# A change to a kernel

A Trainium2 kernel in raw Bass. Each change is traced through the code before it is run; then its result is given, and at the end why.

## The inputs

From the reference program:

~~~python
D_MODEL = 1024
BATCH = 1
SEQ = 128
DEPTH = 2
DEC_BATCH = 1
DEC_SEQ = 256
PAST_LEN = 128
GRID_W = 64
N_BRANCH = 4
BRANCH_W = D_MODEL // 4
POOL_GROUPS = 4
POOL_GC = BRANCH_W // POOL_GROUPS
POOL_WINDOWS = (2, 4, 8, 16)
DA_HEADS = 4
DA_HD = BRANCH_W // DA_HEADS
DA_D = DA_HD // 2
FT_GROUPS = 4
FT_GC = BRANCH_W // FT_GROUPS
MLA_HEADS = 4
MLA_NOPE = 64
MLA_ROPE = 32
MLA_V = 64
MLA_QK = MLA_NOPE + MLA_ROPE
Q_LORA = 192
KV_LORA = 128
FFN_HIDDEN = 2816
CONV_W = 3
ROPE_BASE = 10000.0
EPS = 1e-6
Q_BLOCK = 128
GATE_COLS = N_BRANCH * D_MODEL
POOL_COLS = BRANCH_W
DA_COLS = 3 * DA_HEADS * DA_HD
FT_COLS = BRANCH_W
MLA_COLS = Q_LORA + KV_LORA + MLA_ROPE
IN_COLS = GATE_COLS + POOL_COLS + DA_COLS + FT_COLS + MLA_COLS
IN_SPLITS = [GATE_COLS, GATE_COLS + POOL_COLS, GATE_COLS + POOL_COLS + DA_COLS,
             GATE_COLS + POOL_COLS + DA_COLS + FT_COLS]
kernel_name = 'hybrid_diffusion_prefix_trunk_step'
~~~

The reference program's inputs, by name, type and shape:

~~~text
x_prompt: float32 [1, 128, 1024]
x_sample: float32 [1, 256, 1024]
c: float32 [1, 1024]
c_ctx: float32 [1024]
cache_diff_k: float32 [1, 2, 128, 4, 64]
cache_diff_v: float32 [1, 2, 128, 4, 64]
cache_mla_ckv: float32 [1, 2, 128, 128]
cache_mla_krope: float32 [1, 2, 128, 32]
w_ada: float32 [2, 1024, 6144]
b_ada: float32 [2, 6144]
g_norm1: float32 [2, 1024]
g_norm2: float32 [2, 1024]
w_in: float32 [2, 1024, 5728]
pool_w: float32 [2, 4, 64, 64]
pool_scale: float32 [2, 256]
diff_qnorm: float32 [2, 32]
diff_knorm: float32 [2, 32]
diff_lambda: float32 [2, 4, 32]
diff_subln: float32 [2, 64]
mla_qa_norm: float32 [2, 192]
w_uq: float32 [2, 192, 384]
mla_kv_norm: float32 [2, 128]
w_ukv: float32 [2, 128, 512]
mla_qnorm: float32 [2, 96]
mla_knorm: float32 [2, 96]
w_branch: float32 [2, 4, 256, 1024]
w_out: float32 [2, 1024, 1024]
w_up: float32 [2, 1024, 5632]
conv_w: float32 [2, 3, 5632]
conv_b: float32 [2, 5632]
w_down: float32 [2, 2816, 1024]
~~~

## The kernel

This version passes the check below. Parts that the changes do not touch are left out, as marked.

~~~python
import math
from contextlib import ExitStack
import concourse.bass as bass
from concourse import mybir
F32 = mybir.dt.float32
F32R = mybir.dt.float32r
ACT = mybir.ActivationFunctionType
ALU = mybir.AluOpType
AX = mybir.AxisListType.X
P = 128
D = 1024
KD = D // P
DEPTH = 2
CTX, LAT, PAST = 128, 256, 128
L0 = CTX
TOK = CTX + LAT
GRID_W = 64
HEADS = 4
HD = 64
DAD = 32
QKW = 96
NOPE, ROPE, VW = 64, 32, 64
QL, KVL = 192, 128
FFN = 2816
FB = FFN // P
EPS = 1e-6
WINDOWS = (2, 4, 8, 16)
UNIT = KD * P
SLOTS = 4
U_MIX, U_GATE, U_BR, U_OUT, U_UP, U_DN = 13, 32, 8, 8, 2 * FB, 3 * KD
# ... lines 31 to 35 left out
UNITS = D0 + U_DN
SKIP = 7
ADA = 48
HEAD = 16
START_ADA = 6
WARM = 11
CHUNK = (1, 0, 2, 3, 4, 5)
ADA_ORDER = ([(0, q, k) for q in range(6) for k in range(KD)]
# ... lines 44 to 47 left out
ADA_AT = {unit: c for c, unit in enumerate(ADA_ORDER)}
ATTN_ADA = (HEAD + KD, 72)
MIX_ADA = (7, 9, 10, 11)
NORM_ADA = (40, 88)
UP_ADA, DOWN_ADA, HOLE_ADA = 48, 56, 64
RING = [*range(16, 40), *range(48, 64), *range(72, 88)]
ADA_STEP = ([0] * 12 + [2, 2, 2, 2, 0, 0, 2, 0, 2, 0, 2, 2],) * 2
ADA_TAIL = (0, 0)
MOD_STEP = {17: 3}
STRIP = 32
PREP_GATES = 8
SCORE_BANK = (2, 3, 6, 7)
UQ_BANK, UK_BANK = (3, 2, 6, 7), (2, 6, 7, 4)
FOURIER_BANK, POOL_BANK = (5, 2, 6), (3, 7)
STEPS = 24
MIX = ["xa0", "xa1", "q0", "q1", "k0", "k1", "xc0", "xc1", "v0", "v1", "cq", "ckv", "cqr"]
PJ = {n: i for i, n in enumerate(("xa0", "xa1", "xc0", "xc1", "q0", "q1", "k0", "k1", "cq", "ckv", "cqr"))}
SPLIT_ORDER = (0, 1, 4, 5, 2, 3, 6, 7)
SQUARES = 5
BRANCH = [(d, n) for d in range(2) for n in range(3)] + [(0, 3), (1, 3)] + [(d, n) for d in range(2, KD) for n in range(4)]
BRANCH_BANK = [(0, 1, 3, 6, 2, 4, 5)[use % 7] for use in range(len(BRANCH))]
OUT_BANK = (2, 5, 4, 0)
SUM_BANK = (4, 3)
GATED = 4
MERGED_AT = [BRANCH.index((d, 3)) + 1 for d in range(KD)]
HEAD_PARAMS = 8 + 8 + ADA
# ... lines 74 to 81 left out
PW = _n
SQUARED = ("q0", "q1", "k0", "k1", "cq", "ckv", "cqr")
CCOL = {n: (i * P, (i + 1) * P) for i, n in enumerate(("ones", "ident", "ones32", "ones64"))}
CCOL["dft"] = (4 * P, 6 * P)
CCOL["cos"] = (6 * P, 8 * P)
CCOL["sin"] = (8 * P, 10 * P)
CCOL["spread"] = (10 * P, 11 * P)
CW = 11 * P
ROTATE = [j ^ 8 for j in range(32)]
TP_C, TP_L = 0, 4 * CTX
TF_C = TP_L + 4 * 2 * LAT
TF_L = TF_C + 2 * CTX
TW = TF_L + 2 * 2 * LAT
HC = 2 * PAST + HEADS * HD + PAST + PAST
def mod_bank(layer, q):
    return (6, 0) if (layer, q) == (1, 2) else (7, 2 * P * (q % 2))
def score_bank(i, m):
    return SCORE_BANK[2 * (i % 2) + m] if i < 12 else SCORE_BANK[0]
def half(h):
    return slice(h % 2 * NOPE, h % 2 * NOPE + NOPE)
class Links:
    def __init__(self, eng, sem):
        self.eng, self.sem, self.n = eng, sem, 0
    def __call__(self, ins):
        self.n += 1
        return ins.then_inc(self.sem, 1)
    def wait(self, but=0):
        self.eng.wait_ge(self.sem, self.n - but)
def program(nc, stream, start_w, ada_w, start_ada, params, caches, consts, time_consts, x_in, cond,
            y_out, k_out, v_out, ckv_out, krope_out):
    ctx = ExitStack()
    with ctx:
        def tile(name, width, offset, dt=F32, parts=P):
            offset = -(-offset // 32) * 32
            return nc.alloc_sbuf_tensor_at(name, [parts, width], dt, offset=offset), offset + 4 * width
        def sem(name):
            return ctx.enter_context(nc.semaphore(name))
        def blocks(t, width=TOK):
            return t[:, :].rearrange("p (k t) -> p k t", t=width)
# ... lines 121 to 142 left out
        sc2_t, o = tile("scale2", 2 * KD, o)
        cond_t, o = tile("cond", 2 * KD, o)
        conds_t, o = tile("cond_silu", STRIP * KD, o)
        condx_t, o = tile("cond_raw", 2 * KD, o)
        sm, o = tile("small", 24, o)
        top = o
        gate_a, o = tile("gates_a", PREP_GATES * TOK, top)
        tail = o
        tc, o = tile("time_consts", TW, tail)
        rs_at = -(-o // 32) * 32
        rs_t, o = tile("rstd", 4 * (TOK + PAST), o)
        z_t, o = tile("pool_z", 3 * 2 * P, o)
        fa_t, o = tile("fourier_a", 3 * 4 * P, o)
        prep_end = o
        gate_b, o = tile("gates_b", (U_GATE - PREP_GATES) * TOK, tail)
        o = max(o, prep_end)
        first_at = o
        br_t, o = tile("branch", 8 * TOK, o)
        val_at = o
# ... lines 162 to 206 left out
        mhi, mlo, br, pj = blocks(mhi_t), blocks(mlo_t), blocks(br_t), blocks(pj_t)
# ... lines 208 to 218 left out
        branch_bank = [BRANCH_BANK[BRANCH.index((d, n))] for d in range(KD) for n in range(4)]
        ftmp = ft_t[:, :].rearrange("p (a n t) -> p a n t", a=2, n=4)
        gates = [blocks(gate_a)[:, g] if g < PREP_GATES else blocks(gate_b)[:, g - PREP_GATES]
                 for g in range(U_GATE)]
        rs = blocks(rs_t, TOK + PAST)
        exps = wide_t[:, 4 * TOK:4 * TOK + 4 * 384].rearrange("p (a m k) -> p a m k", a=2, m=2)
        pts = (pt_t[:, :], pj_t[:, PJ["cq"] * TOK:PJ["cq"] * TOK + 3 * P])
        pt = [t.rearrange("p (k q) -> p k q", q=P) for t in pts]
        rsn = rs_t[:, 0:TOK]
        zz, fa = blocks(z_t, 2 * P), blocks(fa_t, 4 * P)
        wb = [(whi[s][:, :].rearrange("p (k m) -> p k m", m=P), wlo[s][:, :].rearrange("p (k m) -> p k m", m=P))
              for s in range(SLOTS)]
        wv = [(whi[s][:, :].rearrange("p (k m) -> p k m", m=2 * P), wlo[s][:, :].rearrange("p (k m) -> p k m", m=2 * P))
              for s in range(SLOTS)]
        small = sm[:, :]
        EPSC, NEGLAM, GSUB = small[:, 0:1], small[:, 1:2], small[:, 2:3]
        def pc(name, a=0, b=None, p0=0, p1=P):
            lo, hi = PCOL[name]
            return par[p0:p1, lo + a:(hi if b is None else lo + b)]
        def cc(name, p0=0, p1=P, a=0, b=None):
            lo, hi = CCOL[name]
            return cn[p0:p1, lo + a:(hi if b is None else lo + b)]
        def strip(g):
            return slice(32 * g, 32 * g + 32)
        def head_sums():
            return cn[:, CCOL["ones32"][0]:CCOL["ones32"][1]:4]
        def head_spread(g):
            return cn[strip(g), CCOL["spread"][0]:CCOL["spread"][1]]
        def row_spread(g):
            return cn[strip(g), CCOL["ident"][0] + 32 * g:CCOL["ident"][0] + 32 * g + 1].to_broadcast([32, QKW])
        bank = [ctx.enter_context(nc.psum_tensor(f"bank{i}", [P, 512], F32)) for i in range(8)]
        RANGES = ((0, CTX, 0), (L0, TOK, 1))
        TILES = (0, L0, L0 + P)
# ... lines 252 to 273 left out
        lam_prod, lam_exp = sem("lam_prod_ready"), sem("lam_exp")
        psq, pss, prs = sem("prep_sq"), sem("prep_ss"), sem("prep_rstd")
        da_normed, ckv_normed, da_roped = sem("da_normed"), sem("ckv_normed"), sem("da_roped")
        uq_done, uq_out, uqsq, uqss, uqrs, uq_normed = (
            sem(n) for n in ("uq_done", "uq_out", "uq_sq", "uq_ss", "uq_rstd", "uq_normed"))
        da_spread, uq_spread, uk_spread = sem("da_spread"), sem("uq_spread"), sem("uk_spread")
        uk_done, uk_out, kr_copied, uksq, ukss, ukrs, uk_normed = (
            sem(n) for n in ("uk_done", "uk_out", "kr_copied", "uk_sq", "uk_ss", "uk_rstd", "uk_normed"))
        vm_done, vm_out, mla_roped = sem("vm_done"), sem("vm_out"), sem("mla_roped")
        tm1_done, tm1_out, tm2_done, tm2_out = sem("tm1_done"), sem("tm1_out"), sem("tm2_done"), sem("tm2_out")
        scores_done, nm_ready, exp_done, probs_ready, turned, turned_out, av_done, av_out = (
            sem(n) for n in ("scores_done", "negmax_ready", "exp_done", "probs_ready", "turned", "turned_out",
                             "av_done", "av_out"))
        subsq, subss, subrs, sub_out = sem("sub_sq"), sem("sub_ss"), sem("sub_rstd"), sem("sub_out")
        br_hi, br_lo = sem("branch_hi"), sem("branch_lo")
        br_done, gated_ready, merged_ready, mrg_hi, mrg_lo = (
            sem(n) for n in ("branch_done", "gated_ready", "merged_ready", "merged_hi", "merged_lo"))
        x1_ready, x2_ready = sem("x1_ready"), sem("x2_ready")
        tap1, conv_g, conv_v, mlp_tanh, mlp_full, mlp_hi, mlp_lo = (
            sem(n) for n in ("tap1", "conv_gate", "conv_val", "mlp_tanh", "mlp_full", "mlp_hi", "mlp_lo"))
        FROM = 1
        block = ctx.enter_context(nc.Block())
        @block.sync
        def _(sp):
            def load_ada(n):
                c = RING[n]
                sp.wait_ge(ada_done, max(RING[n - 2] + 1, HEAD) if n >= 2 else HEAD)
                sp.dma_start(ada[n % 2][:, :], ada_w[c - HEAD:c - HEAD + 1, :, :].rearrange("a p n -> (a p) n")).then_inc(ada_loaded[n % 2], 16)
            def load_norm_ada(l, n):
                c = NORM_ADA[l] + n
                sp.dma_start(norm_ada[n][:, :], ada_w[c - HEAD:c - HEAD + 1, :, :].rearrange("a p n -> (a p) n")
                             ).then_inc(norm_ada_loaded[n // 4], 16)
            def load_hole_ada(n):
                c = HOLE_ADA + n
                sp.dma_start(heada[:, n], ada_w[c - HEAD:c - HEAD + 1, :, :].rearrange("a p n -> (a p) n")
                             ).then_inc(hole_ada_loaded[n // 4], 16)
# ... lines 310 to 324 left out
            for l in range(DEPTH):
                def load_unit(u, i=0):
                    n = l * UNITS + i * SLOTS + u - SKIP
                    if n >= SLOTS:
                        sp.wait_ge(unit_done, FROM + SKIP + n - SLOTS + 1)
                    sp.dma_start(raw[n % SLOTS][:, :],
                                 stream[n:n + 1, :, :].rearrange("a p n -> (a p) n")
                                 ).then_inc(raw_loaded[n % SLOTS], 16)
                def load_params(c0, c1, done):
                    sp.dma_start(par[:, c0:c1], params[l:l + 1, :, c0:c1].rearrange("a p n -> (a p) n")).then_inc(done, 16)
# ... lines 335 to 345 left out
                if l == 0:
                    sp.wait_ge(unit_done, FROM + SKIP)
                sp.dma_start(tc[:, :], time_consts).then_inc(tc_loaded, 16)
                first_step = G0 + PREP_GATES
# ... lines 350 to 405 left out
        def _(pool):
            nc.gpsimd.memset(small[:, 0:1], EPS).then_inc(eps_ready, 1)
            own = Links(pool, pool_own)
            for l in range(DEPTH):
                def sum_squares(n):
                    at = (l * 2 + n - 1) * SQUARES
                    pool.wait_ge(sq_ready, at + 2)
                    own(nc.gpsimd.tensor_tensor(wide[:, 0:2, :], wide[:, 0:2, :], wide[:, 2:4, :], ALU.add))
                    pool.wait_ge(sq_ready, at + 3)
                    own(nc.gpsimd.tensor_tensor(wide[:, 4, :], wide[:, 4, :], wide[:, 5, :], ALU.add))
                    own.wait(1)
                    own(nc.gpsimd.tensor_tensor(wide[:, 0, :], wide[:, 0, :], wide[:, 1, :], ALU.add))
                    own.wait()
                    nc.gpsimd.tensor_tensor(wide[:, 0, :], wide[:, 0, :], wide[:, 4, :], ALU.add).then_inc(sq_summed, 1)
                if l > 0:
                    sum_squares(0)
                pool.wait_ge(da_normed, l * 4 + 4)
                pool.wait_ge(mix_out, (l + 1) * U_MIX)
                pool.dma_start(k_out[l:l + 1, :, :].rearrange("a p n -> (a p) n").rearrange("p (b t) -> p b t", t=CTX),
                               pj[:, PJ["k0"]:PJ["k1"] + 1, 0:CTX]).then_inc(stored, 16)
                pool.dma_start(v_out[l:l + 1, :, :].rearrange("a p n -> (a p) n"), val[:, 0, :]).then_inc(stored, 16)
                pool.dma_start(krope_out[l:l + 1, :, :].rearrange("a p n -> (a p) n"),
                               pj[NOPE:QKW, PJ["cqr"], 0:CTX]).then_inc(stored, 16)
                pool.wait_ge(ckv_normed, l + 1)
                pool.dma_start(ckv_out[l:l + 1, :, :].rearrange("a p n -> (a p) n"),
                               pj[:, PJ["ckv"], 0:CTX]).then_inc(stored, 16)
                pool.wait_ge(stored, l * 64 + 64)
                for d in range(KD):
                    g = gated[d % GATED]
                    pool.wait_ge(gated_ready, FROM + l * KD * 4 + MERGED_AT[d])
                    if d >= 4:
                        pool.wait_ge(mrg_lo, l * KD + d - 3)
                    own(nc.gpsimd.tensor_tensor(g[:, 0:2, :], g[:, 0:2, :], g[:, 2:4, :], ALU.add))
                    own.wait()
                    nc.gpsimd.tensor_tensor(msum[:, d % 4, :], g[:, 0, :], g[:, 1, :], ALU.add).then_inc(merged_ready, 1)
                sum_squares(1)
        @block.scalar
        def _(act):
            def A(out, in_, func, **kw):
                return nc.scalar.activation(out, in_, func, **kw)
            def logs():
                nc.scalar.preload_act_table_set("natural_log_exp_and_others")
            def tanhs():
                nc.scalar.preload_act_table_set("exp_and_others")
# ... lines 450 to 453 left out
            def square(k, n=2):
                A(wide[:, k:k + n, :], x[:, k:k + n, :], ACT.Square).then_inc(sq_ready, 1)
# ... lines 456 to 459 left out
            for l in range(DEPTH):
                def split(u, i=0):
                    n = l * UNITS + i * SLOTS + u - SKIP
                    s = n % SLOTS
                    act.wait_ge(raw_loaded[s], 16 * (n // SLOTS + 1))
                    if n >= SLOTS:
                        act.wait_ge(unit_done, FROM + SKIP + n - SLOTS + 1)
                    A(whi[s][:, :], raw[s][:, :], ACT.Copy).then_inc(hi_ready, 1)
                def rstds(items, after={}):
                    for i in range(len(items) + 1):
                        if i < len(items):
                            out, ss, width, ready, (semaphore, count) = items[i]
                            act.wait_ge(semaphore, count)
                            own(A(out, ss, ACT.Ln, scale=1.0 / width, bias=EPSC[0:out.shape[0]]))
                        if i >= 1:
                            out, ready = items[i - 1][0], items[i - 1][3]
                            own.wait(1 if i < len(items) else 0)
                            A(out, out, ACT.Exp, scale=-0.5).then_inc(ready, 1)
                        if i in after:
                            after[i]()
# ... lines 480 to 495 left out
                def start_high(j):
                    act.wait_ge(start_w_loaded[j], 16)
                    A(start_hi[j][:, :], start_raw[j][:, :], ACT.Copy).then_inc(start_w_hi, 1)
                norm(0)
                if l == 0:
                    for u in range(SKIP, SKIP + 3):
                        split(u)
                for u in range(U_MIX):
# ... lines 504 to 512 left out
                    if name in PJ:
                        rows = QKW if name == "cqr" else P
                        b = u if u < (3 if l else SKIP) else u % 2
                        A(pj[0:rows, PJ[name], :], bank[b][0:rows, 0:TOK], ACT.Copy).then_inc(mix_out, 1)
                    elif name == "v0":
                        A(val[:, 0:2, :], bank[u % 2][:, :].rearrange("p (t c) -> p t c", t=2), ACT.Copy).then_inc(mix_out, 1)
                    else:
                        A(val[:, 2, :], bank[u % 2][:, 0:2 * P], ACT.Copy).then_inc(mix_out, 1)
                    if name in SQUARED:
                        i, rows = SQUARED.index(name), NOPE if name == "cqr" else P
                        act.wait_ge(mix_out, l * U_MIX + u + 1)
                        A(wide[0:rows, i, :], pj[0:rows, PJ[name], :], ACT.Square).then_inc(psq, 1)
                def gate(g):
                    u = G0 + g
                    act.wait_ge(unit_done, FROM + l * UNITS + u + 1)
                    if g < PREP_GATES:
                        A(gates[g], bank[u % 2][:, 0:TOK], ACT.Copy).then_inc(gate_ready, 1)
                    else:
                        A(gates[g], bank[u % 2][:, 0:TOK], ACT.Tanh, scale=0.5).then_inc(gate_ready, 1)
# ... lines 532 to 536 left out
                for h in range(HEADS):
# ... lines 538 to 540 left out
                    act.wait_ge(uq_done, l * HEADS + h + 1)
                    A(qm[0:QKW, h, :], bank[4 + h][0:QKW, 0:TOK], ACT.Copy).then_inc(uq_out, 1)
                act.wait_ge(uq_out, (l + 1) * HEADS)
                A(wide[0:QKW, 0:4, :], qm[0:QKW, :, :], ACT.Square).then_inc(uqsq, 1)
                act.wait_ge(tm1_done, l * 5 + 1)
                A(zz[:, 0:2, :], bank[2][:, :].rearrange("p (t c) -> p t c", t=2), ACT.Copy).then_inc(tm1_out, 1)
                act.wait_ge(tm1_done, l * 5 + 2)
                A(zz[:, 2, :], bank[3][:, 0:2 * P], ACT.Copy).then_inc(tm1_out, 1)
                gate(2)
                split(G0 + 5)
                rstds([(rs_t[:, TOK:2 * TOK], bank[4][:, 0:TOK], QKW, uqrs, (uqss, l + 1))])
                act.wait_ge(vm_done, l * 2 + 1)
                A(vm[:, 0:2, :], bank[3][:, :].rearrange("p (t c) -> p t c", t=2), ACT.Copy).then_inc(vm_out, 1)
                act.wait_ge(uk_out, l * 5 + 1)
                act.wait_ge(kr_copied, (l + 1) * 2)
# ... lines 556 to 564 left out
                act.wait_ge(vm_done, l * 2 + 2)
                A(vm[:, 2:4, :], bank[3][:, :].rearrange("p (t c) -> p t c", t=2), ACT.Copy).then_inc(vm_out, 1)
                gate(5)
                split(G0 + 8)
                gate(6)
                split(G0 + 9)
                for t in range(3):
                    act.wait_ge(tm1_done, l * 5 + 3 + t)
                    A(fa[:, t, :], bank[FOURIER_BANK[t]][:, :], ACT.Copy).then_inc(tm1_out, 1)
                for b in range(2):
                    act.wait_ge(tm2_done, l * 4 + b + 1)
                    A(br[:, b, :], bank[POOL_BANK[b]][:, 0:TOK], ACT.Copy, scale=pc("pool_scale", b, b + 1)).then_inc(tm2_out, 1)
                gate(7)
                for b in range(2):
                    act.wait_ge(tm2_done, l * 4 + b + 3)
                    A(br[:, 4 + b, :], bank[4 + b][:, 0:TOK], ACT.Copy).then_inc(tm2_out, 1)
                tanhs()
                def turn_out(i):
                    act.wait_ge(turned, l * STEPS + i + 1)
                    act.wait_ge(av_done, FROM + l * STEPS // 2 + i // 2)
                    n = P if (i // 4) % 3 == 0 else 3 * P
                    A(pts[i % 2][:, 0:n], bank[4][:, 0:n], ACT.Copy).then_inc(turned_out, 1)
                def split_branch(n):
                    b = SPLIT_ORDER[n]
                    A(branch_hi[b], br[:, b, :], ACT.Copy).then_inc(br_hi, 1)
                for i in range(STEPS):
                    if i >= 2:
# ... lines 592 to 595 left out
                    c = 8 + 8 * (i % 2)
                    for m in range(maps):
                        ins = A(exps[:, i % 2, m, 0:n], bank[score_bank(i, m)][:, 0:n], ACT.Exp,
                                scale=DAD ** -0.5 if i < 12 else QKW ** -0.5,
                                bias=small[:, c + 2 + m:c + 3 + m], accum_out=small[:, c + 4 + m:c + 5 + m])
                    ins.then_inc(exp_done, 1)
                    split(G0 + PREP_GATES + i + 2)
                    if 2 <= i < 6:
                        if i == 2:
                            act.wait_ge(tm2_out, (l + 1) * 4)
                        split_branch(i - 2)
                    if i in (19, 20):
                        act.wait_ge(sub_out, (l + 1) * 2)
                        split_branch(i - 15)
                    if i < PREP_GATES:
                        act.wait_ge(gate_ready, l * U_GATE + i + 1)
                        A(gates[i], gates[i], ACT.Tanh, scale=0.5)
                    if i == 16:
                        logs()
# ... lines 615 to 618 left out
                    if i == 14:
                        act.wait_ge(av_out, FROM + l * 6 + 3)
                        A(wide[:, 0:2, :], br[:, 2:4, :], ACT.Square).then_inc(subsq, 1)
                turn_out(STEPS - 2)
                split(B0 + 2)
# ... lines 624 to 629 left out
                for d in range(KD + 1):
# ... lines 631 to 634 left out
                    if d >= 1:
                        act.wait_ge(merged_ready, l * KD + d)
                        A(mhi[:, d - 1, :], msum[:, (d - 1) % 4, :], ACT.Copy, scale=0.5).then_inc(mrg_hi, 1)
                for d in range(KD - 1):
                    if d in (2, 4, 6):
# ... lines 640 to 650 left out
                for i in range(FB // 2):
                    for j in range(2):
# ... lines 653 to 667 left out
                        A(ghi[:, i * 2 + j, :], f[:, 3, :],
                          ACT.Copy).then_inc(mlp_hi, 1)
                for u in range(3, U_DN + 1):
                    if u < U_DN:
# ... lines 672 to 684 left out
        def _(dve):
            V = nc.vector
            setup = sem("setup")
            V.memset(conds_t[:, :], 0.0).then_inc(setup, 1)
            dve.wait_ge(cond_exp, 1)
            V.tensor_scalar(condx, condx, 1.0, None, ALU.add).then_inc(setup, 1)
            dve.wait_ge(setup, 2)
            V.reciprocal(condx, condx).then_inc(setup, 1)
# ... lines 693 to 700 left out
            for h in range(2):
# ... lines 702 to 706 left out
                V.tensor_tensor(wide[:, 4 * h:4 * h + 2, :], wide[:, 4 * h:4 * h + 2, :], wide[:, 4 * h + 2:4 * h + 4, :],
                                ALU.add).then_inc(start_sq_sum, 1)
            own = Links(dve, dve_own)
            for l in range(DEPTH):
                def split(u, i=0):
                    n = l * UNITS + i * SLOTS + u - SKIP
                    s = n % SLOTS
                    dve.wait_ge(hi_ready, n + 1)
                    V.tensor_tensor(wlo[s][:, :], raw[s][:, :], whi[s][:, :].bitcast(F32), ALU.subtract).then_inc(lo_ready, 1)
                def low(out, full, high):
                    return V.tensor_tensor(out, full, high.bitcast(F32), ALU.subtract)
# ... lines 718 to 733 left out
                def scales(out, k0, gain):
                    own.wait()
                    own(V.scalar_tensor_tensor(out, mod[:, k0:k0 + KD, :], 1.0,
                                               pc(gain).unsqueeze(2).to_broadcast([P, KD, 2]), ALU.add, ALU.mult))
# ... lines 738 to 755 left out
                def start_low(j):
                    dve.wait_ge(start_w_hi, j + 1)
                    V.tensor_tensor(start_lo[j][:, :], start_raw[j][:, :], start_hi[j][:, :].bitcast(F32), ALU.subtract
                                    ).then_inc(start_w_lo, 1)
# ... lines 760 to 797 left out
                def lambdas():
                    lam = pc("lam").rearrange("p (a b d) -> p a b d", a=2, b=2)
                    lp = lamp_t[:, :].rearrange("p (a d) -> p a d", a=2)
                    dve.wait_ge(par_loaded, 32 * l + 32)
                    own(V.tensor_tensor(lp, lam[:, :, 0, :], lam[:, :, 1, :], ALU.mult))
                    own.wait()
                    V.reduce_sum(small[:, 4:6], lp, AX).then_inc(lam_prod, 1)
                    dve.wait_ge(lam_exp, l + 1)
                    own(V.tensor_tensor(small[:, 1:2], small[:, 7:8], small[:, 6:7], ALU.subtract))
                    own.wait()
                    own(V.tensor_tensor(NEGLAM, NEGLAM, pc("lam_init"), ALU.subtract))
                    own(V.tensor_tensor(GSUB, pc("subln"), pc("one_minus_init"), ALU.mult))
                for u in range(1 if l else SKIP + 1, U_MIX):
# ... lines 811 to 818 left out
                    if u == U_MIX - 1:
# ... lines 820 to 822 left out
                        for i, (n0, n1) in enumerate((("q0", "q1"), ("k0", "k1"))):
# ... lines 824 to 831 left out
                            own.wait()
                            V.tensor_tensor(xs, xs, tmp, ALU.add).then_inc(da_roped, 1)
                dve.wait_ge(prs, l * 3 + 2)
                r = pj[:, PJ["ckv"], :]
# ... lines 836 to 891 left out
                def attention_out(i):
                    n, c0 = (2 if i < 12 else 6), TILES[(i // 4) % 3]
                    dve.wait_ge(av_done, FROM + (l * STEPS + i + 1) // 2)
                    V.tensor_copy(br[:, n:n + 2, c0:c0 + P],
                                  bank[5][:, 0:2 * P].rearrange("p (b t) -> p b t", b=2)).then_inc(av_out, 1)
                def low_branch(n):
                    b = SPLIT_ORDER[n]
                    dve.wait_ge(br_hi, l * 8 + n + 1)
                    low(brl[:, b, :], br[:, b, :], branch_hi[b]).then_inc(br_lo, 1)
                def maxima(i):
                    maps = 2 if i < 12 else 1
                    n = P if (i // 4) % 3 == 0 else 3 * P
                    c = 8 + 8 * (i % 2)
                    dve.wait_ge(scores_done, l * STEPS + i + 1)
                    for m in range(maps):
                        own(V.reduce_max(small[:, c + m:c + m + 1], bank[score_bank(i, m)][:, 0:n], AX))
                    own.wait()
                    V.tensor_scalar(small[:, c + 2:c + 2 + maps], small[:, c:c + maps],
                                    -(DAD if i < 12 else QKW) ** -0.5, None, ALU.mult).then_inc(nm_ready, 1)
# ... lines 911 to 949 left out
                def merged_low(d):
                    dve.wait_ge(mrg_hi, l * KD + d + 1)
                    V.scalar_tensor_tensor(mlo[:, d, :], msum[:, d % 4, :], 0.5, mhi[:, d, :].bitcast(F32),
                                           ALU.mult, ALU.subtract).then_inc(mrg_lo, 1)
# ... lines 954 to 976 left out
                def residual(d, b, gate0, done):
                    for a, e, c in RANGES:
                        ins = V.scalar_tensor_tensor(x[:, d, a:e], bank[b][:, a:e], mod[:, gate0 + d, c:c + 1], x[:, d, a:e],
                                                     ALU.mult, ALU.add)
                    ins.then_inc(done, 1)
# ... lines 982 to 1037 left out
        def _(pe):
            T = nc.tensor
            def modulate(w, c):
                at, q, k = ADA_ORDER[c]
                b, c0 = mod_bank(at, q)
                n = 2 * P
                for strip in range(4):
                    p0 = STRIP * strip
                    ins = T.matmul(bank[b][p0:p0 + STRIP, c0:c0 + n], conds[:, k, :], w[:, strip * n:(strip + 1) * n],
                                   start=k == 0, stop=k == KD - 1)
                ins.then_inc(ada_done, 1)
            def ring_ada(c0, c1):
                for c in range(c0, c1):
                    at, q, k = ADA_ORDER[c]
                    n = RING.index(c)
                    if k == 0 and (at, q) != (1, 2):
                        pe.wait_ge(mod_read, FROM + 6 * at + q)
                    pe.wait_ge(ada_loaded[n % 2], 16 * (n // 2 + 1))
                    modulate(ada[n % 2], c)
            def norm_units(l):
                pe.wait_ge(mod_read, FROM + 6 * l + 5)
                for n in range(KD):
                    if n % 4 == 0:
                        pe.wait_ge(norm_ada_loaded[n // 4], 64 * (l + 1))
                    modulate(norm_ada[n], NORM_ADA[l] + n)
            def hole_units():
                for n in range(KD):
                    if n % 4 == 0:
                        pe.wait_ge(hole_ada_loaded[n // 4], 64)
                    modulate(heada[:, n], HOLE_ADA + n)
            pe.wait_ge(ones_loaded, 16)
            for l in range(DEPTH):
                def unit_ready(u, i=0):
                    n = l * UNITS + i * SLOTS + u - SKIP
                    pe.wait_ge(hi_ready, n + 1)
                    pe.wait_ge(lo_ready, n + 1)
                def dense(out, u, ws, hi, lo, first=True, last=True):
                    s = (l * UNITS + u - SKIP) % SLOTS
                    n = len(ws)
                    for k, w in enumerate(ws):
                        T.matmul(out, wb[s][0][:, w, :], hi[k], start=first and k == 0, stop=False)
                        T.matmul(out, wb[s][0][:, w, :], lo[k], start=False, stop=False)
                        ins = T.matmul(out, wb[s][1][:, w, :], hi[k], start=False, stop=last and k == n - 1)
                    return ins
                HI = [ahi[:, k, :] for k in range(KD)]
                LO = [alo[:, k, :] for k in range(KD)]
# ... lines 1084 to 1100 left out
                def square_sums(n):
                    out, at = bank[SUM_BANK[n]][:, 0:TOK], (l * 2 + n - 1) * SQUARES
                    pe.wait_ge(sq_summed, l * 2 + n)
                    T.matmul(out, cc("ones"), wide[:, 0, :], start=True, stop=False)
                    pe.wait_ge(sq_ready, at + SQUARES - 1)
                    T.matmul(out, cc("ones"), wide[:, KD - 2, :], start=False, stop=False)
                    pe.wait_ge(sq_ready, at + SQUARES)
                    T.matmul(out, cc("ones"), wide[:, KD - 1, :], start=False, stop=True).then_inc(ss_done, 1)
                def start_squares():
                    for _ in range(WARM):
                        T.matmul(bank[6][:, 0:P], cc("ones"), cc("ones"), start=True, stop=True)
                    for h in range(2):
                        pe.wait_ge(start_sq_sum, h + 1)
                        for k in (4 * h, 4 * h + 1):
                            ins = T.matmul(bank[4][:, 0:TOK], cc("ones"), wide[:, k, :], start=k == 0, stop=k == 5)
                    ins.then_inc(ss_done, 1)
                def start_modulate(j):
                    w = start_ada_buf[j % START_ADA]
                    pe.wait_ge(start_ada_loaded[j % START_ADA], 16 * (j // START_ADA + 1))
                    if j >= 1:
                        pe.wait_ge(start_read, j)
                    n = 2 * STRIP
                    for k in range(KD):
                        for strip in range(4):
                            p0, c = STRIP * strip, (k * 4 + strip) * n
                            ins = T.matmul(bank[7][p0:p0 + STRIP, j * n:(j + 1) * n], conds[:, k, :], w[:, c:c + n],
                                           start=k == 0, stop=k == KD - 1)
                    ins.then_inc(ada_done, 2)
                def start_products(j):
                    pe.wait_ge(start_w_lo, j + 1)
                    pe.wait_ge(norm_lo, j + 1)
                    for u in range(SKIP):
                        out = bank[u][:, 0:TOK]
                        wh, wl = start_hi[j][:, u * P:(u + 1) * P], start_lo[j][:, u * P:(u + 1) * P]
                        T.matmul(out, wh, HI[j], start=j == 0, stop=False)
                        T.matmul(out, wh, LO[j], start=False, stop=False)
                        ins = T.matmul(out, wl, HI[j], start=False, stop=j == KD - 1)
                        if j == KD - 1:
                            ins.then_inc(unit_done, 1)
# ... lines 1140 to 1168 left out
                for u in range(3 if l else SKIP, U_MIX):
                    if MIX[u] == "v0":
                        values(u)
                    elif MIX[u] in PJ:
# ... lines 1173 to 1178 left out
                        if u == U_MIX - 2:
                            pe.wait_ge(prs, l * 3 + 1)
                            for i in range(4):
                                T.matmul(bank[2 + i][:, 0:TOK], head_spread(i), rs_t[strip(i), 0:TOK],
                                         start=True, stop=True).then_inc(da_spread, 1)
                        unit_ready(u)
                        pe.wait_ge(mix_out, l * U_MIX + u - 1 if l or u > SKIP else 2)
                        dense(bank[u % 2][:, 0:TOK], u, range(KD), HI, LO).then_inc(unit_done, 1)
                    if l == 0 and MIX[u] != "v1" and u + (MIX[u] == "v0") in MIX_ADA:
                        c = HEAD + 2 * MIX_ADA.index(u + (MIX[u] == "v0"))
                        ring_ada(c, c + 2)
                def gate(g):
                    u = G0 + g
                    unit_ready(u)
                    if g < 2:
                        pe.wait_ge(mix_out, (l + 1) * U_MIX - 1 + g)
                    else:
                        pe.wait_ge(gate_ready, l * U_GATE + g - 1)
                    dense(bank[u % 2][:, 0:TOK], u, range(KD), HI, LO).then_inc(unit_done, 1)
                gate(0)
                pe.wait_ge(mod_read, FROM + 6 * l + 3)
                pe.wait_ge(psq, l * 7 + 7)
                T.matmul(bank[7][:, 0:TOK], cc("ones"), wide[:, 5, :], start=True, stop=True).then_inc(pss, 1)
                T.matmul(bank[6][:, 0:TOK], cc("ones"), wide[:, 4, :], start=True, stop=False)
                T.matmul(bank[6][:, 0:TOK], cc("ones", 0, NOPE), wide[0:NOPE, 6, :], start=False, stop=True).then_inc(pss, 1)
                gate(1)
                pe.wait_ge(prs, (l + 1) * 3)
# ... lines 1206 to 1209 left out
                for h in range(HEADS):
                    T.matmul(bank[4 + h][0:QKW, 0:TOK], pc("w_uq_b", h * QKW, (h + 1) * QKW, 0, NOPE), pj[0:NOPE, PJ["cqr"], :],
                             start=False, stop=True).then_inc(uq_done, 1)
                for t, c0 in enumerate(TILES):
                    for b in range(2):
# ... lines 1215 to 1221 left out
                def latent_values(t):
                    src = ca[:, 512:512 + PAST] if t == 3 else pj[:, PJ["ckv"], TILES[t]:TILES[t] + P]
                    return T.matmul(bank[3][:, (t % 2) * 256:(t % 2) * 256 + 256].rearrange("p (h c) -> p h c", h=HEADS),
                                    src, wk[:, :, NOPE:], start=True, stop=True)
# ... lines 1226 to 1238 left out
                for h in range(HEADS):
                    T.matmul(bank[4 + h // 2][half(h), 0:TOK], wk[:, h, 0:NOPE], pj[:, PJ["ckv"], :],
                             start=True, stop=True).then_inc(uk_done, 1)
                pe.wait_ge(vm_out, l * 2 + 1)
                pe.wait_ge(uk_out, l * 5 + 1)
                for h in range(HEADS):
                    T.matmul(bank[UQ_BANK[h]][0:QKW, 0:TOK], row_spread(h), rs_t[strip(h), TOK:2 * TOK],
                             start=True, stop=True).then_inc(uq_spread, 1)
                gate(4)
                pe.wait_ge(uksq, (l + 1) * 2)
# ... lines 1249 to 1252 left out
                T.matmul(bank[5][0:QKW, :], cc("ones", 0, QKW, 0, QKW), wide_t[0:QKW, 4 * TOK:4 * TOK + 512],
                         start=True, stop=True).then_inc(ukss, 1)
                pe.wait_ge(uq_normed, l * HEADS + 1)
                latent_values(2)
# ... lines 1257 to 1260 left out
                for h in range(HEADS):
                    T.matmul(bank[UK_BANK[h]][0:QKW, 0:TOK], row_spread(h), rs_t[strip(h), 2 * TOK:3 * TOK],
                             start=True, stop=True).then_inc(uk_spread, 1)
                gate(6)
                pe.wait_ge(ukrs, (l + 1) * 2)
# ... lines 1266 to 1283 left out
                            c = TP_L + (g * 2 + t) * LAT
                            ins = T.matmul(bank[POOL_BANK[b]][r:r + HD, L0:TOK], zz[:, 1 + t, g * HD:(g + 1) * HD],
                                           tc[:, c:c + LAT], start=t == 0, stop=t == 1)
                    ins.then_inc(tm2_done, 1)
                gate(7)
                pe.wait_ge(tm1_out, (l + 1) * 5)
                pe.wait_ge(uk_normed, l * 5 + 4)
                for b in range(2):
                    for q in range(2):
                        T.matmul(bank[4 + b][:, 0:CTX], fa[:, 0, (2 * b + q) * P:(2 * b + q + 1) * P],
                                 tc[:, TF_C + q * CTX:TF_C + (q + 1) * CTX], start=q == 0, stop=q == 1)
                    for t in range(2):
                        for q in range(2):
                            c = TF_L + (q * 2 + t) * LAT
                            ins = T.matmul(bank[4 + b][:, L0:TOK], fa[:, 1 + t, (2 * b + q) * P:(2 * b + q + 1) * P],
                                           tc[:, c:c + LAT], start=t == 0 and q == 0, stop=t == 1 and q == 1)
                    ins.then_inc(tm2_done, 1)
                pe.wait_ge(tm2_out, l * 4 + 2)
                pe.wait_ge(da_roped, FROM + (l + 1) * 2)
                def pair_scores(i):
                    qt, b = (i // 4) % 3, i % 4 // 2
                    q0 = TILES[qt]
                    if i >= 1:
                        pe.wait_ge(exp_done, l * STEPS + i)
                    rows = [slice(r * DAD, (r + 1) * DAD) for r in range(4)]
                    qs = [pj[r, PJ["q0"] + b, q0:q0 + P] for r in rows]
                    for r in range(4):
                        keys = pj[rows[r], PJ["k0"] + b, 0:CTX] if qt == 0 else pj[rows[r], PJ["k0"] + b, L0:TOK]
                        ins = T.matmul(bank[SCORE_BANK[r]][:, 0:CTX if qt == 0 else LAT], qs[r], keys, start=True, stop=True)
                    if qt:
                        for r in range(4):
                            ins = T.matmul(bank[SCORE_BANK[r]][:, LAT:LAT + PAST], qs[r], ca[rows[r], b * PAST:(b + 1) * PAST],
                                           start=True, stop=True)
                    ins.then_inc(scores_done, 2)
                def scores(i):
                    qt, h = (i // 4) % 3, i % 4
                    q0 = TILES[qt]
                    pe.wait_ge(exp_done, l * STEPS + i)
                    q, out = qm[0:QKW, h, q0:q0 + P], bank[score_bank(i, 0)]
                    if qt == 0:
                        ins = T.matmul(out[:, 0:P], q, km[0:QKW, h, 0:CTX], start=True, stop=True)
                    else:
                        T.matmul(out[:, 0:LAT], q, km[0:QKW, h, L0:TOK], start=True, stop=True)
                        ins = T.matmul(out[:, LAT:LAT + PAST], q, kmp[0:QKW, h, :], start=True, stop=True)
                    ins.then_inc(scores_done, 1)
                def turn(i):
                    pe.wait_ge(probs_ready, l * STEPS + i + 1)
                    pe.wait_ge(turned_out, FROM + l * STEPS + i)
                    n = 1 if (i // 4) % 3 == 0 else 3
                    for k in range(n):
                        ins = T.transpose(bank[4][:, k * P:(k + 1) * P], exps[:, i % 2, 0, k * P:(k + 1) * P], cc("ident"))
                    ins.then_inc(turned, 1)
# ... lines 1336 to 1353 left out
                for i in range(STEPS):
                    if i == 12:
                        pe.wait_ge(uk_normed, (l + 1) * 5)
                    if i == 16:
                        pe.wait_ge(mla_roped, FROM + (l + 1) * 4)
                    if i >= 12:
                        scores(i)
                    elif i % 2 == 0:
                        pair_scores(i)
                    if i == 2:
                        pe.wait_ge(tm2_out, (l + 1) * 4)
                    if i >= 2:
                        turn(i - 2)
                    if i == 16:
                        pe.wait_ge(subsq, l + 1)
                        for b in range(2):
                            T.matmul(bank[(6, 3)[b]][:, 0:TOK], cc("ones64"), wide[:, b, :], start=True, stop=True).then_inc(subss, 1)
                    gate(PREP_GATES + i)
                    if i >= 3 and i % 2 == 1:
                        weigh(i - 2)
# ... lines 1374 to 1400 left out
                MH = [mhi[:, k, :] for k in range(KD)]
                ML = [mlo[:, k, :] for k in range(KD)]
# ... lines 1403 to 1438 left out
def _constants():
# ... lines 1440 to 1442 left out
    def put(name, a):
        cn[:a.shape[0], CCOL[name][0]:CCOL[name][0] + a.shape[1]] = a
# ... lines 1445 to 1455 left out
    for name, fn in (("cos", np.cos), ("sin", np.sin)):
# ... lines 1457 to 1459 left out
        put(name, np.tile(np.concatenate([s * rows, rows, s * cols, cols]), (4, 1)))
    tc = np.zeros((P, TW), f)
    for n_tok, p0, f0 in ((CTX, TP_C, TF_C), (LAT, TP_L, TF_L)):
        tt = np.arange(n_tok)
        tiles = n_tok // P
        for g, w in enumerate(WINDOWS):
            lo, hi = np.clip(tt - w // 2, 0, n_tok), np.clip(tt + w // 2, 0, n_tok)
            m = ((tt[:, None] >= lo[None, :]) & (tt[:, None] < hi[None, :])) / (hi - lo)[None, :] - np.eye(n_tok)
            for k in range(tiles):
                c = p0 + (g * tiles + k) * n_tok
                tc[:, c:c + n_tok] = m[k * P:(k + 1) * P]
        ang = 2 * np.pi * (np.outer(tt, tt) % n_tok) / n_tok
        s = 1.0 / math.sqrt(n_tok * HD)
        for q, m in enumerate((np.cos(ang) * s, -np.sin(ang) * s)):
            for k in range(tiles):
                c = f0 + (q * tiles + k) * n_tok
                tc[:, c:c + n_tok] = m[k * P:(k + 1) * P]
    return cn, tc
def kernel(**inputs):
    import numpy as np
    import concourse.bacc as bacc
    from concourse.bass_utils import run_bass_kernel_spmd
    w = {k: np.asarray(v) for k, v in inputs.items()}
    f = np.float32
    def units(a, n):
        k = a.shape[0] // P
        return a.reshape(k, P, n, P).transpose(2, 1, 0, 3).reshape(n, P, k * P)
# ... lines 1487 to 1490 left out
    for l in range(DEPTH):
# ... lines 1492 to 1515 left out
        def put(name, a):
            a = np.asarray(a)
            par[l, :a.shape[0], PCOL[name][0]:PCOL[name][0] + a.shape[1]] = a
# ... lines 1519 to 1524 left out
        put("qn", np.tile(w["diff_qnorm"][l], 4)[:, None])
        put("kn", np.tile(w["diff_knorm"][l], 4)[:, None])
        put("subln", np.tile(w["diff_subln"][l], 2)[:, None])
# ... lines 1528 to 1561 left out
    args = {k: nc.dram_tensor(k, v.shape, F32, kind="ExternalInput").ap() for k, v in arrays.items()}
    args |= {k: nc.dram_tensor(k, v, F32, kind="ExternalOutput").ap() for k, v in outs.items()}
# ... lines 1564 to 1574 left out
~~~

## The check

Each version is built for the chip and then run in the instruction-level simulator with its race detector on. The run must end, and the outputs must be finite and agree with the reference within bounds. A version can fail by a data race, a semaphore race, a deadlock, NaN or inf, wrong values, a read of memory that it has not written, or a refusal by the build. The simulator fills memory that was never written with NaN and refuses most reads of bytes that still belong to an earlier tile.

## Change 1, to the kernel above

~~~diff
--- before.py
+++ after.py
@@ -90,8 +90,10 @@
 ROTATE = [j ^ 8 for j in range(32)]
 TP_C, TP_L = 0, 4 * CTX
 TF_C = TP_L + 4 * 2 * LAT
-TF_L = TF_C + 2 * CTX
-TW = TF_L + 2 * 2 * LAT
+HALF_C, HALF_L = CTX // 2 + 1, LAT // 2 + 1
+HALVES = HALF_C + HALF_L
+TF_L = TF_C + 2 * HALF_C
+TW = TF_L + 2 * 2 * HALF_L
 HC = 2 * PAST + HEADS * HD + PAST + PAST
 def mod_bank(layer, q):
     return (6, 0) if (layer, q) == (1, 2) else (7, 2 * P * (q % 2))
@@ -149,7 +151,8 @@
         gate_a, o = tile("gates_a", PREP_GATES * TOK, top)
         tail = o
         tc, o = tile("time_consts", TW, tail)
-        rs_at = -(-o // 32) * 32
+        rs_at = -(-max(o, top + 7 * 4 * SKIP * P) // 32) * 32
+        o = rs_at
         rs_t, o = tile("rstd", 4 * (TOK + PAST), o)
         z_t, o = tile("pool_z", 3 * 2 * P, o)
         fa_t, o = tile("fourier_a", 3 * 4 * P, o)
@@ -225,6 +228,7 @@
         pts = (pt_t[:, :], pj_t[:, PJ["cq"] * TOK:PJ["cq"] * TOK + 3 * P])
         pt = [t.rearrange("p (k q) -> p k q", q=P) for t in pts]
         rsn = rs_t[:, 0:TOK]
+        waves = [rs_t[:, 2 * b * HALVES:2 * (b + 1) * HALVES].rearrange("p (q c) -> p q c", q=2) for b in range(2)]
         zz, fa = blocks(z_t, 2 * P), blocks(fa_t, 4 * P)
         wb = [(whi[s][:, :].rearrange("p (k m) -> p k m", m=P), wlo[s][:, :].rearrange("p (k m) -> p k m", m=P))
               for s in range(SLOTS)]
@@ -280,6 +284,7 @@
         uk_done, uk_out, kr_copied, uksq, ukss, ukrs, uk_normed = (
             sem(n) for n in ("uk_done", "uk_out", "kr_copied", "uk_sq", "uk_ss", "uk_rstd", "uk_normed"))
         vm_done, vm_out, mla_roped = sem("vm_done"), sem("vm_out"), sem("mla_roped")
+        fourier_read, fourier_out = sem("fourier_read"), sem("fourier_out")
         tm1_done, tm1_out, tm2_done, tm2_out = sem("tm1_done"), sem("tm1_out"), sem("tm2_done"), sem("tm2_out")
         scores_done, nm_ready, exp_done, probs_ready, turned, turned_out, av_done, av_out = (
             sem(n) for n in ("scores_done", "negmax_ready", "exp_done", "probs_ready", "turned", "turned_out",
@@ -430,6 +435,15 @@
                 pool.dma_start(ckv_out[l:l + 1, :, :].rearrange("a p n -> (a p) n"),
                                pj[:, PJ["ckv"], 0:CTX]).then_inc(stored, 16)
                 pool.wait_ge(stored, l * 64 + 64)
+                for b in range(2):
+                    pool.wait_ge(fourier_read, l * 2 + b + 1)
+                    even, odd, out = waves[b][:, 0, :], waves[b][:, 1, :], br[:, 4 + b, :]
+                    for c, t, n in ((0, 0, CTX), (HALF_C, L0, LAT)):
+                        h = n // 2
+                        nc.gpsimd.tensor_tensor(out[:, t:t + h + 1], even[:, c:c + h + 1], odd[:, c:c + h + 1], ALU.add
+                                                ).then_inc(fourier_out, 1)
+                        nc.gpsimd.tensor_tensor(out[:, t + n - 1:t + h:-1], even[:, c + 1:c + h], odd[:, c + 1:c + h], ALU.subtract
+                                                ).then_inc(fourier_out, 1)
                 for d in range(KD):
                     g = gated[d % GATED]
                     pool.wait_ge(gated_ready, FROM + l * KD * 4 + MERGED_AT[d])
@@ -577,7 +591,7 @@
                 gate(7)
                 for b in range(2):
                     act.wait_ge(tm2_done, l * 4 + b + 3)
-                    A(br[:, 4 + b, :], bank[4 + b][:, 0:TOK], ACT.Copy).then_inc(tm2_out, 1)
+                    A(waves[b], bank[4 + b][:, :].rearrange("p (q c) -> p q c", q=2)[:, :, 0:HALVES], ACT.Copy).then_inc(fourier_read, 1)
                 tanhs()
                 def turn_out(i):
                     act.wait_ge(turned, l * STEPS + i + 1)
@@ -602,7 +616,8 @@
                     split(G0 + PREP_GATES + i + 2)
                     if 2 <= i < 6:
                         if i == 2:
-                            act.wait_ge(tm2_out, (l + 1) * 4)
+                            act.wait_ge(tm2_out, (l + 1) * 2)
+                            act.wait_ge(fourier_out, (l + 1) * 8)
                         split_branch(i - 2)
                     if i in (19, 20):
                         act.wait_ge(sub_out, (l + 1) * 2)
@@ -1290,15 +1305,16 @@
                 pe.wait_ge(uk_normed, l * 5 + 4)
                 for b in range(2):
                     for q in range(2):
-                        T.matmul(bank[4 + b][:, 0:CTX], fa[:, 0, (2 * b + q) * P:(2 * b + q + 1) * P],
-                                 tc[:, TF_C + q * CTX:TF_C + (q + 1) * CTX], start=q == 0, stop=q == 1)
-                    for t in range(2):
-                        for q in range(2):
-                            c = TF_L + (q * 2 + t) * LAT
-                            ins = T.matmul(bank[4 + b][:, L0:TOK], fa[:, 1 + t, (2 * b + q) * P:(2 * b + q + 1) * P],
-                                           tc[:, c:c + LAT], start=t == 0 and q == 0, stop=t == 1 and q == 1)
+                        c = q * 256
+                        T.matmul(bank[4 + b][:, c:c + HALF_C], fa[:, 0, (2 * b + q) * P:(2 * b + q + 1) * P],
+                                 tc[:, TF_C + q * HALF_C:TF_C + (q + 1) * HALF_C], start=True, stop=True)
+                        for t in range(2):
+                            k = TF_L + (q * 2 + t) * HALF_L
+                            ins = T.matmul(bank[4 + b][:, c + HALF_C:c + HALF_C + HALF_L],
+                                           fa[:, 1 + t, (2 * b + q) * P:(2 * b + q + 1) * P],
+                                           tc[:, k:k + HALF_L], start=t == 0, stop=t == 1)
                     ins.then_inc(tm2_done, 1)
-                pe.wait_ge(tm2_out, l * 4 + 2)
+                pe.wait_ge(tm2_out, (l + 1) * 2)
                 pe.wait_ge(da_roped, FROM + (l + 1) * 2)
                 def pair_scores(i):
                     qt, b = (i // 4) % 3, i % 4 // 2
@@ -1361,7 +1377,7 @@
                     elif i % 2 == 0:
                         pair_scores(i)
                     if i == 2:
-                        pe.wait_ge(tm2_out, (l + 1) * 4)
+                        pe.wait_ge(fourier_read, (l + 1) * 2)
                     if i >= 2:
                         turn(i - 2)
                     if i == 16:
@@ -1471,9 +1487,10 @@
         ang = 2 * np.pi * (np.outer(tt, tt) % n_tok) / n_tok
         s = 1.0 / math.sqrt(n_tok * HD)
         for q, m in enumerate((np.cos(ang) * s, -np.sin(ang) * s)):
+            h = n_tok // 2 + 1
             for k in range(tiles):
-                c = f0 + (q * tiles + k) * n_tok
-                tc[:, c:c + n_tok] = m[k * P:(k + 1) * P]
+                c = f0 + (q * tiles + k) * h
+                tc[:, c:c + h] = m[k * P:(k + 1) * P, 0:h]
     return cn, tc
 def kernel(**inputs):
     import numpy as np
~~~

### Trace

1. The diff, hunk by hunk.
- Constants: HALF_C = 65, HALF_L = 129, HALVES = 194; TF_L and TW shrink.
- Layout: rs_at gains a floor and `o = rs_at`; rs_t, z_t and fa_t move.
- `waves`: two views in rs_t.
- Two semaphores: fourier_read and fourier_out.
- Pool: eight tensor_tensor per layer from waves into br[:, 4+b].
- ACT: copies banks 4 and 5 into waves instead of br; at i == 2 it waits tm2_out 2 per layer and fourier_out 8 per layer.
- PE: half-width Fourier matmuls at columns 0 and 256; two waits are renamed or recounted.
- `_constants`: only the first n/2+1 DFT columns are stored.

2. Constants and table. TF_C = 512 + 2048 = 2560, TF_L = 2690, TW = 3206. The writer puts m at `f0 + (q * tiles + k) * h`: context 2560 and 2625, latent 2690, 2819, 2948, 3077, ending at 3206 = TW. PE reads `TF_C + q * HALF_C` and `TF_L + (q * 2 + t) * HALF_L`, the same numbers. The table and its reader agree.

3. PSUM layout. For b = 0, q = 0: context goes to columns 0..64, latent to 65..193. For q = 1: 256..320 and 321..449. All are inside 512. Does a later start spoil an earlier group? The Trainium skill's page "PSUM — Partial Sum Buffer" says a starting matmul clears bits over the bank, not data. Context is one matmul with start and stop. Latent t = 0 starts and t = 1 follows immediately with start False, so its columns' bits are set. No start falls between the two, so no sum is lost.

4. ACT copy. Input `bank[4 + b]...[:, :, 0:HALVES]` is [128, 2, 194]; output waves[b] is [128, 2, 194]. ACT may read PSUM and write SBUF. Every column read (0..193, 256..449) was written by the matmuls before tm2_done l*4+b+3. Shapes and contents hold.

5. Mirror arithmetic. Context: out 0..64 = even + odd; then `out[:, 127:64:-1]` has 63 elements, 127 down to 65, against even[1:64], also 63. Latent: out 128..256 from waves 65..193; then 383:256:-1, 127 elements, against 66..192, also 127. Column k lands at n-k: 127 for k = 1, 65 for k = 63. Cosine is symmetric and the sine part flips sign, so subtraction is right. Columns 0..383 are all written once. GpSimd takes SBUF operands only, as needed. Whether the builder's slicing takes step -1 is not settled by a printed line; no rule of the Trainium skill forbids a negative free-dimension step. This remains a small doubt.

6. Semaphore counts. fourier_read: 2 per layer; Pool waits l*2+b+1, thus 1, 2, 3, 4. fourier_out: two b by two ranges by two ops = 8; ACT waits 8 and 16, all of them. tm2_out: ACT's pool-branch loop still gives 2; PE waits (l+1)*2 and ACT at i == 2 waits (l+1)*2. tm2_done still gives 4 per layer. Each new semaphore has one incrementing engine. Printed waits on tm2_out all changed; left-out ones cannot be judged.

7. Can the Pool stall ACT for ever? Before the new adds the Pool waits da_normed, mix_out, ckv_normed and stored; in layer 1 `sum_squares(0)` comes ahead of these and waits sq_ready and the Pool's own count. The first three come from preparation, before the attention loop; the stores depend only on them. ACT reaches fourier_read before i == 2, and the Pool's first gated_ready wait comes after the adds. No cycle closes on these lines.

8. PSUM reuse. `turn(0)` writes bank 4 at i = 2 and weigh follows at i = 3. PE waits fourier_read (l+1)*2 at i == 2, incremented by the reads of banks 4 and 5. Score banks 3 and 7 need the pool-branch copies, covered by tm2_out (l+1)*2. The released banks are exactly those read.

9. Does waves overwrite live rstd? It covers rs_t 0..775: the DA columns, the query columns 384..767 and eight columns of 768..1151. PE's spread matmuls over these precede the Fourier matmuls in PE order; matmuls complete in order, and ACT waits tm2_done. The past-key rstd location is in left-out lines; the unread fifth uk_normed could matter only if it lived below 776. The buffer has room from 1152 on, and nothing printed places it lower.

10. Who may overwrite waves while the Pool reads? gate_b aliases. tail + 12824 rounds to 12832 bytes, column 3208, so waves spans 3208..3983: gates 16 to 18. PE computes gate 16 at i = 8, and ACT writes it no earlier than that, after its i == 2 wait on all eight fourier_out increments. Layer 1's rs writes follow that same wait in ACT order. A store into waves under a Pool read is excluded.

11. The rest of rs_t shifts from column 3840 to 3208, so gates 16..21 alias it instead of 18..23. Reads of spread rstd by PE precede their gate matmuls. A past-key rstd at 1536..2047 would lie at 4744..5255, gates 20 and 21, whose matmuls follow PE's i == 12 wait on uk_normed 5. Were it at 1152, gate 19 at i = 11 would be touched first; then ordering would rest on nm_ready and unseen vector-engine order. z_t and fa_t are read by PE before tm2_done.

12. Floor of rs_at: 7*4*7*128 = 25088 above top; tc ends at 12288 + 12824 = 25112, so the floor is already met and rs_at is 25120. prep_end falls to 30240 past tail's start offset terms reduced, well below gate_b's end, so first_at stays. Tiles in left-out lines that depend on rs_at cannot be checked.

13. br consumers. ACT's split_branch(2) and (3) read blocks 4 and 5 after i == 2's wait; the vector engine's low follows br_hi. The Pool's writes in layer 1 follow fourier_read from ACT, which earlier wrote these blocks itself at that place, so the Pool inherits ACT's knowledge of layer 0's readers. Pool ops write disjoint columns and read what ACT wrote; no Pool-to-Pool dependence arises between cores.

14. Weighing. No fault follows from printed lines. The riskiest new access is the Pool's read of waves in memory that gates 16 to 18 reuse; `act.wait_ge(fourier_out, (l + 1) * 8)` closes it. Remaining doubts are the reversed slice, the shifted rs_t neighbours and left-out users of rs_at. The forecast is a pass.

Verdict before the run: it passes the check (chance of passing: 76 in 100).

### Result

The version passed the check. It also gave the right result on a Trainium2 chip.

## Why change 1 passed

A near version read memory that it had not written, or went out of bounds:

~~~text
RuntimeError: Attempt to read data for psum tensor bank4 (id: 5) accessed memory that's partially uninitialized
~~~

From that version to this one:

~~~diff
--- before.py
+++ after.py
@@ -92,4 +92,5 @@
 TF_C = TP_L + 4 * 2 * LAT
 HALF_C, HALF_L = CTX // 2 + 1, LAT // 2 + 1
+HALVES = HALF_C + HALF_L
 TF_L = TF_C + 2 * HALF_C
 TW = TF_L + 2 * 2 * HALF_L
@@ -151,5 +152,6 @@
         tail = o
         tc, o = tile("time_consts", TW, tail)
-        rs_at = -(-o // 32) * 32
+        rs_at = -(-max(o, top + 7 * 4 * SKIP * P) // 32) * 32
+        o = rs_at
         rs_t, o = tile("rstd", 4 * (TOK + PAST), o)
         z_t, o = tile("pool_z", 3 * 2 * P, o)
@@ -227,4 +229,5 @@
         pt = [t.rearrange("p (k q) -> p k q", q=P) for t in pts]
         rsn = rs_t[:, 0:TOK]
+        waves = [rs_t[:, 2 * b * HALVES:2 * (b + 1) * HALVES].rearrange("p (q c) -> p q c", q=2) for b in range(2)]
         zz, fa = blocks(z_t, 2 * P), blocks(fa_t, 4 * P)
         wb = [(whi[s][:, :].rearrange("p (k m) -> p k m", m=P), wlo[s][:, :].rearrange("p (k m) -> p k m", m=P))
@@ -435,5 +438,5 @@
                 for b in range(2):
                     pool.wait_ge(fourier_read, l * 2 + b + 1)
-                    even, odd, out = fa[:, b, 0:256], fa[:, b, 256:512], br[:, 4 + b, :]
+                    even, odd, out = waves[b][:, 0, :], waves[b][:, 1, :], br[:, 4 + b, :]
                     for c, t, n in ((0, 0, CTX), (HALF_C, L0, LAT)):
                         h = n // 2
@@ -589,5 +592,5 @@
                 for b in range(2):
                     act.wait_ge(tm2_done, l * 4 + b + 3)
-                    A(fa[:, b, :], bank[4 + b][:, :], ACT.Copy).then_inc(fourier_read, 1)
+                    A(waves[b], bank[4 + b][:, :].rearrange("p (q c) -> p q c", q=2)[:, :, 0:HALVES], ACT.Copy).then_inc(fourier_read, 1)
                 tanhs()
                 def turn_out(i):
~~~

The easiest break was the evacuation of partly filled PSUM banks. For each bank the Fourier matmuls write columns 0..193 and 256..449 only. The ACT copy takes `rearrange("p (q c) -> p q c", q=2)[:, :, 0:HALVES]`, with HALVES = 65 + 129 = 194: exactly those columns, into a [128, 2, 194] view.

The near version copied `bank[4 + b][:, :]`, all 512 columns. The message calls bank4 "partially uninitialized"; it names no columns. Likely they are 450..511: every printed earlier use of bank 4 stops at column 383 or sooner, so 194..255 would hold stale but written data. The rule, that an evacuating copy may read only written memory, comes from the message and the check.

The near version also, at b = 0, copied into `fa[:, b, :]` after only the first bank's `tm2_done`, while PE's second bank still reads `fa[:, 0, ...]`. No wait orders that pair; no run reports it. Giving `waves` its own place in rs_t removes it: PE's printed reads of those columns, the spreads, come before the Fourier matmuls, and `act.wait_ge(tm2_done, l * 4 + b + 3)` follows. Later, gates 16 to 18 reuse the bytes only after `act.wait_ge(fourier_out, (l + 1) * 8)`.

The trace in hindsight. Step 4 decided it: it matched the columns read, 0..193 and 256..449, against the columns written. Steps 9 and 10 closed the new place of `waves`: columns 0..775 of rs_t, gates 16 to 18. Step 5's doubt about the step of -1 is settled: the build took it, and both the simulator and the chip gave the right result. Steps 9, 11 and 12 left the place of the past-key rstd, the vector-engine order and other users of rs_at to left-out lines; the simulator, with its race detector, found no fault there.

To carry over. When a change makes matmuls fill only part of a PSUM bank, compare the columns that the evacuating copy reads with those written, and check that the copy's destination is not still an operand of a later matmul.
